# Pool-engine bookkeeping around saving and regathering expert result rows: the one-element tick buffer, its semaphores and the instructions that signal through it

A Trainium2 kernel in raw Bass, reviewed for correctness before it was run.

## The reference

~~~python
import jax, jax.numpy as jnp
from jax import lax
import numpy as np
D_MODEL = 1024
BATCH = 1
SEQ = 256
DEPTH = 2
N_A = DEPTH // 2
N_B = DEPTH - N_A
N_DENSE = (DEPTH + 1) // 2
N_MOE = DEPTH // 2
HEAD_DIM = 128
N_HEADS_A = D_MODEL // HEAD_DIM
N_KV_HEADS_A = 2
GROUP_A = N_HEADS_A // N_KV_HEADS_A
N_IDX_HEADS = 8
IDX_DIM = 64
MAX_TOPK = 256
N_HEADS_B = D_MODEL // HEAD_DIM
ROPE_THETA = 500000.0
ROT_FRAC = 4
Q_BLOCK = 128
NORM_EPS = 1e-6
D_FF = 2816
N_EXPERTS = 8
TOP_K_EXPERTS = 2
A_Q = N_HEADS_A * HEAD_DIM
A_K = N_KV_HEADS_A * HEAD_DIM
A_V = N_KV_HEADS_A * HEAD_DIM
A_QI = N_IDX_HEADS * IDX_DIM
A_KI = IDX_DIM
A_WI = N_IDX_HEADS
A_IN = A_Q + A_K + A_V + A_QI + A_KI + A_WI
A_SPLITS = (A_Q, A_Q + A_K, A_Q + A_K + A_V, A_Q + A_K + A_V + A_QI, A_Q + A_K + A_V + A_QI + A_KI)
KV_B = 2 * N_HEADS_B * HEAD_DIM
kernel_name = "yoco_dsa_stickbreaking_moe_block"
def rms_norm(x, w):
    xf = x.astype(jnp.float32)
    y = xf * lax.rsqrt(jnp.mean(xf * xf, axis=-1, keepdims=True) + NORM_EPS)
    return (y * w.astype(jnp.float32)).astype(x.dtype)
def partial_rope(x, pos):
    d = x.shape[-1]
    r = d // ROT_FRAC
    half = r // 2
    inv = ROPE_THETA ** (-jnp.arange(half, dtype=jnp.float32) * 2.0 / r)
    ang = pos.astype(jnp.float32)[:, None] * inv[None, :]
    shape = (1, pos.shape[0]) + (1,) * (x.ndim - 3) + (half,)
    cos = jnp.cos(ang).reshape(shape).astype(x.dtype)
    sin = jnp.sin(ang).reshape(shape).astype(x.dtype)
    x1, x2, rest = x[..., :half], x[..., half:r], x[..., r:]
    return jnp.concatenate([x1 * cos - x2 * sin, x2 * cos + x1 * sin, rest], axis=-1)
def swiglu(u, w_gate_up, w_down):
    g, up = jnp.split(u @ w_gate_up, 2, axis=-1)
    return (jax.nn.silu(g) * up) @ w_down
def dsa_attention(h, norm_w, w_in, q_norm_w, k_norm_w, w_out):
    B, S, _ = h.shape
    topk = min(MAX_TOPK, S // 4)
    pos = jnp.arange(S)
    u = rms_norm(h, norm_w)
    q, k, v, qi, ki, wi = jnp.split(u @ w_in, A_SPLITS, axis=-1)
    q = q.reshape(B, S, N_KV_HEADS_A, GROUP_A, HEAD_DIM)
    k = k.reshape(B, S, N_KV_HEADS_A, HEAD_DIM)
    v = v.reshape(B, S, N_KV_HEADS_A, HEAD_DIM)
    q = partial_rope(rms_norm(q, q_norm_w), pos)
    k = partial_rope(rms_norm(k, k_norm_w), pos)
    qi = partial_rope(qi.reshape(B, S, N_IDX_HEADS, IDX_DIM), pos)
    ki = partial_rope(ki[:, :, None, :], pos)[:, :, 0, :]
    wi = wi * (N_IDX_HEADS ** -0.5)
    s_idx = jnp.arange(S)
    scale = HEAD_DIM ** -0.5
    gather = jax.vmap(lambda kb, ib: kb[ib])
    def block(i):
        start = i * Q_BLOCK
        t = start + jnp.arange(Q_BLOCK)
        qb = lax.dynamic_slice_in_dim(q, start, Q_BLOCK, axis=1)
        qib = lax.dynamic_slice_in_dim(qi, start, Q_BLOCK, axis=1)
        wib = lax.dynamic_slice_in_dim(wi, start, Q_BLOCK, axis=1)
        causal = s_idx[None, :] <= t[:, None]
        rel = jax.nn.relu(jnp.einsum('bqhd,bsd->bqhs', qib, ki).astype(jnp.float32) * (IDX_DIM ** -0.5))
        score = jnp.einsum('bqhs,bqh->bqs', rel, wib.astype(jnp.float32))
        score = jnp.where(causal[None], score, -jnp.inf)
        _, sel = lax.top_k(score, topk)
        sel_valid = sel <= t[None, :, None]
        k_sel = gather(k, sel)
        v_sel = gather(v, sel)
        logits = jnp.einsum('bqhgd,bqkhd->bqhgk', qb, k_sel).astype(jnp.float32) * scale
        logits = jnp.where(sel_valid[:, :, None, None, :], logits, -jnp.inf)
        p = jax.nn.softmax(logits, axis=-1).astype(v.dtype)
        o = jnp.einsum('bqhgk,bqkhd->bqhgd', p, v_sel)
        return o.reshape(B, Q_BLOCK, A_Q)
    o = lax.map(block, jnp.arange(S // Q_BLOCK))
    o = jnp.transpose(o, (1, 0, 2, 3)).reshape(B, S, A_Q)
    return o @ w_out
def stick_breaking_attention(h, norm_w, w_q, w_out, k_sb, v_sb):
    B, S, _ = h.shape
    u = rms_norm(h, norm_w)
    q = (u @ w_q).reshape(B, S, N_HEADS_B, HEAD_DIM)
    s_idx = jnp.arange(S)
    scale = HEAD_DIM ** -0.5
    def block(i):
        start = i * Q_BLOCK
        t = start + jnp.arange(Q_BLOCK)
        qb = lax.dynamic_slice_in_dim(q, start, Q_BLOCK, axis=1)
        strict = (s_idx[None, :] < t[:, None])[None, None]
        z = jnp.einsum('bqhd,bshd->bhqs', qb, k_sb).astype(jnp.float32) * scale
        log_beta = jax.nn.log_sigmoid(z)
        log_keep = jnp.where(strict, jax.nn.log_sigmoid(-z), 0.0)
        after = lax.cumsum(log_keep, axis=3, reverse=True) - log_keep
        a = jnp.where(strict, jnp.exp(log_beta + after), 0.0)
        o = jnp.einsum('bhqs,bshd->bqhd', a.astype(v_sb.dtype), v_sb)
        return o.reshape(B, Q_BLOCK, N_HEADS_B * HEAD_DIM)
    o = lax.map(block, jnp.arange(S // Q_BLOCK))
    o = jnp.transpose(o, (1, 0, 2, 3)).reshape(B, S, N_HEADS_B * HEAD_DIM)
    return o @ w_out
def moe_ffn(u, router_w, w_gate_up, w_down):
    B, S, D = u.shape
    tok = u.reshape(B * S, D)
    logits = (tok @ router_w).astype(jnp.float32)
    top_vals, top_idx = lax.top_k(logits, TOP_K_EXPERTS)
    gates = jax.nn.softmax(top_vals, axis=-1)
    dense_gates = jnp.sum(jax.nn.one_hot(top_idx, N_EXPERTS, dtype=jnp.float32) * gates[..., None], axis=1)
    y = jnp.zeros_like(tok)
    for e in range(N_EXPERTS):
        y = y + dense_gates[:, e:e + 1].astype(tok.dtype) * swiglu(tok, w_gate_up[e], w_down[e])
    return y.reshape(B, S, D)
def setup_inputs(seed: int = 0) -> dict:
    key = jax.random.key(seed)
    ks = iter(jax.random.split(key, 32))
    def w(shape, fan_in):
        return jax.random.normal(next(ks), shape, jnp.float32) * (fan_in ** -0.5)
    def gain(shape):
        return 1.0 + 0.02 * jax.random.normal(next(ks), shape, jnp.float32)
    return {
        "x": jax.random.normal(next(ks), (BATCH, SEQ, D_MODEL), jnp.float32),
        "a_norm_w": gain((N_A, D_MODEL)),
        "a_w_in": w((N_A, D_MODEL, A_IN), D_MODEL),
        "a_q_norm_w": gain((N_A, HEAD_DIM)),
        "a_k_norm_w": gain((N_A, HEAD_DIM)),
        "a_w_out": w((N_A, A_Q, D_MODEL), A_Q),
        "kv_norm_w": gain((D_MODEL,)),
        "kv_w": w((D_MODEL, KV_B), D_MODEL),
        "b_norm_w": gain((N_B, D_MODEL)),
        "b_w_q": w((N_B, D_MODEL, N_HEADS_B * HEAD_DIM), D_MODEL),
        "b_w_out": w((N_B, N_HEADS_B * HEAD_DIM, D_MODEL), N_HEADS_B * HEAD_DIM),
        "ffn_norm_w": gain((DEPTH, D_MODEL)),
        "dense_w_gate_up": w((N_DENSE, D_MODEL, 2 * D_FF), D_MODEL),
        "dense_w_down": w((N_DENSE, D_FF, D_MODEL), D_FF),
        "moe_router_w": w((N_MOE, D_MODEL, N_EXPERTS), D_MODEL),
        "moe_w_gate_up": w((N_MOE, N_EXPERTS, D_MODEL, 2 * D_FF), D_MODEL),
        "moe_w_down": w((N_MOE, N_EXPERTS, D_FF, D_MODEL), D_FF),
    }
def reference(x, a_norm_w, a_w_in, a_q_norm_w, a_k_norm_w, a_w_out, kv_norm_w, kv_w,
              b_norm_w, b_w_q, b_w_out, ffn_norm_w, dense_w_gate_up, dense_w_down,
              moe_router_w, moe_w_gate_up, moe_w_down):
    B, S, _ = x.shape
    h = x
    k_sb = v_sb = None
    for l in range(DEPTH):
        if l < N_A:
            h = h + dsa_attention(h, a_norm_w[l], a_w_in[l], a_q_norm_w[l], a_k_norm_w[l], a_w_out[l])
        else:
            j = l - N_A
            h = h + stick_breaking_attention(h, b_norm_w[j], b_w_q[j], b_w_out[j], k_sb, v_sb)
        u = rms_norm(h, ffn_norm_w[l])
        if l % 2 == 0:
            h = h + swiglu(u, dense_w_gate_up[l // 2], dense_w_down[l // 2])
        else:
            m = l // 2
            h = h + moe_ffn(u, moe_router_w[m], moe_w_gate_up[m], moe_w_down[m])
        if l == N_A - 1:
            kv = rms_norm(h, kv_norm_w) @ kv_w
            k_sb, v_sb = jnp.split(kv, 2, axis=-1)
            k_sb = k_sb.reshape(B, S, N_HEADS_B, HEAD_DIM)
            v_sb = v_sb.reshape(B, S, N_HEADS_B, HEAD_DIM)
    return h
_drawn_inputs = setup_inputs
def setup_inputs(seed=0):
    import zlib
    import numpy as np
    out = dict(_drawn_inputs(seed))
    spreads = {}
    factors = {'a_q_norm_w': 3.475, 'a_k_norm_w': 3.697, 'kv_norm_w': 2.736, 'b_norm_w': 3.362}
    for name, (base, spread) in spreads.items():
        noise = np.random.default_rng([zlib.crc32(name.encode()), seed]).standard_normal(out[name].shape)
        drawn = base * np.exp(spread * noise) if base else spread * noise
        out[name] = __import__('jax').numpy.asarray(drawn.astype(out[name].dtype))
    for name, factor in factors.items():
        out[name] = (out[name] * factor).astype(out[name].dtype)
    return out
~~~

## The kernel before

This version passed the check below.

Parts that the change does not touch are left out, as marked.

~~~python
import concourse.bass as bass
from concourse import mybir
from concourse.alu_op_type import AluOpType as ALU
from contextlib import ExitStack
P = 128
TOK = 256
NT = TOK // P
DM = 1024
KD = DM // P
HD = 128
NH = 8
NKV = 2
GROUP = NH // NKV
IH, ID = 8, 64
A_IN = 2120
C_K, C_V, C_QI, C_KI, C_WI = 1024, 1280, 1536, 2048, 2112
TOPK = 64
F = 2816
FSTEP = 256
STEPS = F // FSTEP
NEXP = 8
SLOTS = 96
CHUNKS = -(-TOK // SLOTS)
JOBS = NEXP * CHUNKS
RING = 4
EPS = 1e-6
SCALE = HD ** -0.5
NOT_CAUSAL = -1.0e38
TAKEN = -2.0e38
MASKED = -1.0e30
NO_SLOT = -1.0e4
K_ID, K_BEFORE, K_AFTER, K_ONES, K_IMASK, K_SLOT, K_COS, K_SIN = 0, 128, 256, 384, 512, 768, 864, 896
K_EPS, K_ROW = 928, 929
K_END = 945
NORM_A, NORM_F0, NORM_F1, NORM_KV, NORM_B = range(5)
T_IN, T_OUT, T_DENSE = 0, 5, 7
T_BQ, T_BK, T_BV, T_BO = T_DENSE + STEPS, T_DENSE + STEPS + 2, T_DENSE + STEPS + 4, T_DENSE + STEPS + 6
T_MOE = T_BO + 2
GROUPS = (STEPS + 1) // 2
IN_COLS = [(C_QI, 512), (C_KI, 72), (C_K, 512), (0, 512), (512, 512)]
def program(nc, x, a_norm_w, a_w_in, a_q_norm_w, a_k_norm_w, a_w_out, kv_norm_w, kv_w, b_norm_w,
            b_w_q, b_w_out, ffn_norm_w, dense_w_gate_up, dense_w_down, moe_router_w,
            moe_w_gate_up, moe_w_down, consts, out):
    f32, f32r, i32 = mybir.dt.float32, mybir.dt.float32r, mybir.dt.int32
    ACT = mybir.ActivationFunctionType
    AX = mybir.AxisListType
    ctx = ExitStack()
    with ctx:
        def sb(name, shape, dt=f32):
            return ctx.enter_context(nc.sbuf_tensor(name, shape, dt))
        def sem(name):
            return ctx.enter_context(nc.semaphore(name))
        up_ring = sb("up_ring", [P, RING, 4096])
        dn_ring = sb("dn_ring", [P, RING, 2048])
        up_hi = sb("up_hi", [P, 2, 2048], f32r)
        up_lo = sb("up_lo", [P, 2, 2048], f32r)
        dn_hi = sb("dn_hi", [P, 2, DM], f32r)
        dn_lo = sb("dn_lo", [P, 2, DM], f32r)
        cst = sb("cst", [P, K_END])
        h = sb("h", [P, NT, DM])
        u = sb("u", [P, NT, DM])
        uT_hi = sb("uT_hi", [P, KD, TOK], f32r)
        uT_lo = sb("uT_lo", [P, KD, TOK], f32r)
        q_T = sb("q_T", [P, NH, TOK])
        hid_hi = sb("hid_hi", [P, 512], f32r)
        hid_lo = sb("hid_lo", [P, 512], f32r)
        router_hi = sb("router_hi", [P, KD * NEXP], f32r)
        router_lo = sb("router_lo", [P, KD * NEXP], f32r)
        work = sb("work", [P, 6 * 384])
        kT_a = sb("kT_a", [P, NKV, TOK])
        norm_rows = sb("norm_rows", [5 * KD, P])
        nw = sb("nw", [P, 5 * KD])
        qk_w = sb("qk_w", [P, 2, HD])
        router = sb("router", [P, KD, NEXP])
        mean_sq = sb("mean_sq", [P, 4, NT, 2])
        rs = sb("rs", [P, 4, NT])
        one_out = sb("one_out", [1, 1])
        qk_rs = sb("qk_rs", [P, 3, NT, GROUP])
        w_idx = sb("w_idx", [P, NT, IH])
        top8 = sb("top8", [P, NT, 8])
        soft = sb("soft", [P, 3, NT * NH])
        rt = sb("rt", [P, 10, NT, NEXP])
        slot_of = sb("slot_of", [P, NT, JOBS + 1])
        gate_of = sb("gate_of", [P, NT, JOBS + 1])
        n_last_job = sb("n_last_job", [P, 1], i32)
        rows_f = sb("rows_f", [P, 8, NT, NEXP])
        rows_i = sb("rows_i", [P, 2, NT], i32)
        tick = sb("tick", [1, 1])
        y_rows = nc.dram_tensor("y_rows", (JOBS * SLOTS, DM), f32, kind="Internal").ap()
        ident, before, after = cst[:, K_ID:K_ID + P], cst[:, K_BEFORE:K_BEFORE + P], cst[:, K_AFTER:K_AFTER + P]
        ones, imask = cst[:, K_ONES:K_ONES + P], cst[:, K_IMASK:K_IMASK + 2 * P]
        eps = cst[:, K_EPS:K_EPS + 1]
        slot_no = cst[:, K_SLOT:K_SLOT + SLOTS]
        expert_row = cst[:, K_ROW:K_ROW + NT * NEXP].rearrange("p (t e) -> p t e", t=NT)
        cos = cst[:, K_COS:K_COS + 32].rearrange("p (t f) -> p t f", t=NT)
        sin = cst[:, K_SIN:K_SIN + 32].rearrange("p (t f) -> p t f", t=NT)
        pj_rest = work[:, 0:NT * (A_IN - DM)].rearrange("p (t c) -> p t c", t=NT)
        def proj(c, cols):
            return u[:, :, c:c + cols] if c < DM else pj_rest[:, :, c - DM:c - DM + cols]
        scratch = dn_ring[:, :, :].rearrange("p s c -> p (s c)")
        at = [0]
        def take(n):
            at[0] += n
            assert at[0] <= RING * 2048
            return scratch[:, at[0] - n:at[0]]
        space0, space1, spaceT = take(1024), take(2048), take(3072)
        rel0 = space0.rearrange("p (h s) -> p h s", h=IH)
        rel1 = space1.rearrange("p (h s) -> p h s", h=IH)
        prob0 = space0.rearrange("p (h s) -> p h s", h=NH)
        prob1 = space1.rearrange("p (h s) -> p h s", h=NH)
        probT = spaceT.rearrange("p (h c) -> p h c", h=NH)
        sq = spaceT[:, 0:1024]
        rope_tmp = spaceT[:, 1024:2048]
        qiT = spaceT[:, 2048:3072].rearrange("p (j t) -> p j t", j=IH // 2)
        kiT = take(256)
        ki2 = take(256).rearrange("p (t c) -> p t c", t=NT)
        score = [take(128), take(256)]
        bias = [take(128), take(256)]
        at[0] = 0
        kT_b = take(2048).rearrange("p (h t) -> p h t", h=NH)
        v_b = take(2048).rearrange("p (t c) -> p t c", t=NT)
        att = take(3072).rearrange("p (h c) -> p h c", h=NH)
        u_flat = u[:, :, :].rearrange("p t c -> p (t c)")
        def two_heads(v):
            return v.rearrange("p (h c) -> p h c", h=2)
        absz = [two_heads(work[:, 768 * j:768 * j + 768]) for j in range(2)]
        neg = absz
        lb = [two_heads(u_flat[:, 768 * j:768 * j + 768]) for j in range(2)]
        lk = [two_heads(v) for v in (work[:, 1536:2304], take(768))]
        d_silu = work[:, 0:1024].rearrange("p (b f c) -> p b f c", b=2, f=2)
        d_raw = work[:, 1024:2048].rearrange("p (b f c) -> p b f c", b=2, f=2)
        d_hi = hid_hi[:, :].rearrange("p (f c) -> p f c", f=2)
        d_lo = hid_lo[:, :].rearrange("p (f c) -> p f c", f=2)
        m_hid = work[0:SLOTS, 0:1024].rearrange("p (b c) -> p b c", b=2)
        m_pick = work[:, 1536:1536 + NT * SLOTS].rearrange("p (t c) -> p t c", t=NT)
        m_pickT = work[0:SLOTS, 1792:1792 + TOK]
        q_flat = q_T[:, :, :].rearrange("p h t -> p (h t)")
        route_T = work[0:NEXP, 0:TOK]
        m_y = q_flat[0:SLOTS, 0:DM]
        m_u = q_flat[:, DM:DM + KD * SLOTS]
        m_u_hi = uT_hi[:, :, :].rearrange("p k t -> p (k t)")[:, 0:KD * SLOTS]
        m_u_lo = uT_lo[:, :, :].rearrange("p k t -> p (k t)")[:, 0:KD * SLOTS]
        m_hT_hi = hid_hi[:, 0:4 * SLOTS].rearrange("p (f c) -> p f c", f=4)
        m_hT_lo = hid_lo[:, 0:4 * SLOTS].rearrange("p (f c) -> p f c", f=4)
        y_first = u
        y_second = up_ring[:, (T_MOE + 7) % RING, 0:NT * DM].rearrange("p (t c) -> p t c", t=NT)
        pair = [ctx.enter_context(nc.psum_tensor(f"pair{i}", [P, 1024], f32)) for i in range(4)]
        tile_bank = (0, 1, 7)
        bank = [pair[i // 2][:, 512 * (i % 2):512 * (i % 2) + 512] for i in range(8)]
        consts_in, x_in, rows_in, qkw_in, router_in = (sem(n) for n in
            ("consts_in", "x_in", "rows_in", "qkw_in", "router_in"))
        first_in = sem("first_in")
        up_in = [sem(f"up_in{s}") for s in range(RING)]
        dn_in = [sem(f"dn_in{s}") for s in range(RING)]
        up_h, up_l, up_used = sem("up_h"), sem("up_l"), sem("up_used")
        dn_h, dn_l, dn_used = sem("dn_h"), sem("dn_l"), sem("dn_used")
        router_h, router_l = sem("router_h"), sem("router_l")
        nw_ps, nw_done = sem("nw_ps"), sem("nw_done")
        h_done = sem("h_done")
        sumsq, ms_done, root_done, rs_done, u_done = (sem(n) for n in ("sumsq", "ms_done", "root_done", "rs_done", "u_done"))
        uT_ps, uT_h, uT_l = sem("uT_ps"), sem("uT_h"), sem("uT_l")
        proj_ps, proj_sb = sem("proj_ps"), sem("proj_sb")
        idx_roped, idx_T, idx_T_sb = sem("idx_roped"), sem("idx_T"), sem("idx_T_sb")
        idx_qk, rel_done = sem("idx_qk"), sem("rel_done")
        qk_ms, qk_root, qk_rstd, qk_scaled, qk_roped = (sem(n) for n in ("qk_ms", "qk_root", "qk_rstd", "qk_scaled", "qk_roped"))
        qk_T, qk_T_sb = sem("qk_T"), sem("qk_T_sb")
        logits_ps, rowmax_done, exp_done, prob_done = sem("logits_ps"), sem("rowmax_done"), sem("exp_done"), sem("prob_done")
        probT_ps, probT_sb = sem("probT_ps"), sem("probT_sb")
        o_ps, o_h, o_l = sem("o_ps"), sem("o_h"), sem("o_l")
        res_ps = sem("res_ps")
        dve_chain = sem("dve_chain")
        silu_done, hid_raw, hid_h, hid_l = sem("silu_done"), sem("hid_raw"), sem("hid_h"), sem("hid_l")
        bk_sb, bq_sb = sem("bk_sb"), sem("bq_sb")
        z_ps, z_log, keep_raw, keep_done = sem("z_ps"), sem("z_log"), sem("keep_raw"), sem("keep_done")
        after_ps, expo_done, stick_raw, stick_done = sem("after_ps"), sem("expo_done"), sem("stick_raw"), sem("stick_done")
        v_ps, v_sb = sem("v_ps"), sem("v_sb")
        routeT_ps, routeT_sb = sem("routeT_ps"), sem("routeT_sb")
        route_ps, route_top, route_exp, sel_done = sem("route_ps"), sem("route_top"), sem("route_exp"), sem("sel_done")
        rank_ps, jobs_known = sem("rank_ps"), sem("jobs_known")
        e_silu, e_raw, e_hT, e_hT_h, e_hT_l = sem("e_silu"), sem("e_raw"), sem("e_hT"), sem("e_hT_h"), sem("e_hT_l")
        e_y_act, e_y_dve = sem("e_y_act"), sem("e_y_dve")
        e_pick, e_pickT, e_pickT_sb = sem("e_pick"), sem("e_pickT"), sem("e_pickT_sb")
        e_gather, e_u, e_u_h, e_u_l = sem("e_gather"), sem("e_u"), sem("e_u_h"), sem("e_u_l")
        e_scatter, e_added, out_done = sem("e_scatter"), sem("e_added"), sem("out_done")
        y_out, y_saved = sem("y_out"), sem("y_saved")
        y_in_first = [sem(f"y_in_first{t}") for t in range(NT)]
        y_in_second = [sem(f"y_in_second{t}") for t in range(NT)]
        row_step = sem("row_step")
        block = ctx.enter_context(nc.Block())
        def up_tile(n, cols=512):
            return up_ring[:, n % RING, 0:KD * cols].rearrange("p (k c) -> p k c", k=KD)
        def ffn_up(s):
            return up_ring[:, s, :].rearrange("p (k g c) -> p k g c", k=KD, g=2)
        def ffn_dn(s):
            return dn_ring[:, s, :].rearrange("p (b n) -> p b n", b=2)
        def up_arrived(n):
            return 16 * sum(2 if T_DENSE <= m < T_DENSE + STEPS else 1 for m in range(n % RING, n + 1, RING))
        def dn_arrived(n):
            return 16 * (n // RING + 1)
        def job_arrived(first, i, k, before_jobs, transfers):
            slot = [(first + j) % RING for j in range(STEPS)]
            return k * (16 * transfers * slot.count(slot[i])) + (before_jobs + 16 * transfers * slot[:i + 1].count(slot[i]))
        def job_up_arrived(i, k):
            last = max(n for n in range(T_MOE) if n % RING == (T_MOE + i) % RING)
            return job_arrived(T_MOE, i, k, up_arrived(last), 2)
        def job_dn_arrived(i, k):
            last = max(n for n in range(STEPS) if n % RING == (STEPS + i) % RING)
            return job_arrived(STEPS, i, k, dn_arrived(last), 1)
        def job_free(first, i, k):
            last_user = i - RING if i >= RING else max(range(i, STEPS, RING)) - STEPS
            return k * (2 * STEPS) + 2 * (first + last_user + 1)
        FIRST = 3
        DN_LATE = 2
        def tile_cols(i):
            return 512 if i % STEPS < STEPS - 1 else FSTEP
        def hidden_blocks(g):
            return 4 if g % GROUPS < GROUPS - 1 else 2
        def silu_group(i):
            if i == STEPS + 1:
                return GROUPS
            return i // 2 if i % 2 and i <= STEPS else None
        def hidden_group(i):
            if i == STEPS + 2:
                return GROUPS
            return i // 2 - 1 if i % 2 == 0 and 2 <= i <= STEPS + 1 else None
        def job_piece(first, i, p, k):
            return k * (2 * STEPS) + (2 * (first + i) + p)
        def buffer(ring, n, cols):
            return ring[:, n % 2, 0:cols]
        def raw_piece(n, cols=512):
            return up_ring[:, (n // 2) % RING, 4 * cols * (n % 2):4 * cols * (n % 2 + 1)]
        def piece_cols(n):
            return IN_COLS[n // 2][1] if n < 2 * T_OUT else 512
        @block.sync
        def _(sp):
            for t in range(NT):
                sp.dma_start(h[:, t, :], x[0, P * t:P * t + P, :]).then_inc(x_in, 16)
            sp.dma_start(cst[:, :], consts).then_inc(consts_in, 16)
            sp.dma_start(norm_rows[KD * NORM_B:KD * NORM_B + KD, :], b_norm_w[0].rearrange("(k c) -> k c", c=P))\
              .then_inc(rows_in, 16)
            def columns(n, w, c0, cols=512):
                if n >= RING:
                    sp.wait_ge(up_l, 2 * (n - RING + 1))
                src = w.rearrange("(k p) c -> p k c", p=P)[:, :, c0:c0 + cols]
                if n == 0:
                    sp.dma_start(up_tile(n, cols)[:, 0:4, :], src[:, 0:4, :]).then_inc(first_in, 16)
                    sp.dma_start(up_tile(n, cols)[:, 4:8, :], src[:, 4:8, :]).then_inc(up_in[n % RING], 16)
                else:
                    sp.dma_start(up_tile(n, cols), src).then_inc(up_in[n % RING], 16)
            for j, (c, cols) in enumerate(IN_COLS):
                columns(T_IN + j, a_w_in[0], c, cols)
            for j in range(2):
                columns(T_OUT + j, a_w_out[0], 512 * j)
            dup = dense_w_gate_up[0].rearrange("(k p) (g c) -> p k g c", p=P, g=2)
            ddn = dense_w_down[0].rearrange("(b p) n -> p b n", p=P)
            for i in range(STEPS + DN_LATE):
                if i < STEPS:
                    n = T_DENSE + i
                    sp.wait_ge(up_l, 2 * (n - RING + 1))
                    for g in range(2):
                        sp.dma_start(ffn_up(n % RING)[:, :, g, :], dup[:, :, g, FSTEP * i:FSTEP * (i + 1)])\
                          .then_inc(up_in[n % RING], 16)
                m = i - DN_LATE
                if m == 0:
                    sp.wait_ge(o_ps, 2)
                if m >= RING:
                    sp.wait_ge(dn_l, 2 * (m - RING + 1))
                if m >= 0:
                    sp.dma_start(ffn_dn(m % RING), ddn[:, 2 * m:2 * m + 2, :]).then_inc(dn_in[m % RING], 16)
            for first, w, c0 in ((T_BQ, b_w_q[0], 0), (T_BK, kv_w, 0), (T_BV, kv_w, DM), (T_BO, b_w_out[0], 0)):
                for j in range(2):
                    columns(first + j, w, c0 + 512 * j)
            eup = moe_w_gate_up[0].rearrange("e (k p) (g c) -> e p k g c", p=P, g=2)
            edn = moe_w_down[0].rearrange("e (b p) n -> e p b n", p=P)
            def expert_up(i, e):
                s = (T_MOE + i) % RING
# ... lines 277 to 310 left out
            sp.wait_ge(jobs_known, 1)
            last_job = sp.value_load(n_last_job[0:1, 0:1], min_val=NEXP - 1, max_val=JOBS - 1)
            with sp.If(last_job > NEXP - 1):
                for c in range(1, CHUNKS):
                    job(c * NEXP - 1, NEXP - 1, 0)
                    with sp.Fori(0, NEXP - 1) as e:
                        job(e + c * NEXP, e, e + 1)
            job(last_job, NEXP - 1, None, last=True)
            for t in range(NT):
                for half in range(2):
# ... lines 321 to 325 left out
        def _(pe):
# ... lines 327 to 639 left out
            pe.wait_ge(jobs_known, 1)
            last_job = pe.value_load(n_last_job[0:1, 0:1], min_val=NEXP - 1, max_val=JOBS - 1)
            with pe.If(last_job > NEXP - 1):
                with pe.Fori(NEXP - 1, JOBS - 1) as k:
                    job(k)
            job(last_job, last=True)
            pe.wait_ge(e_pickT_sb, 1)
            for half in range(2):
                pe.wait_ge((e_y_act, e_y_dve)[half], last_job + 2)
                c = slice(512 * half, 512 * half + 512)
                pe.matmul(pair[2][:, c], m_pickT[:, 0:P], m_y[:, c], start=True, stop=True).then_inc(e_scatter, 1)
# ... lines 651 to 654 left out
        def _(act):
# ... lines 656 to 884 left out
            act.wait_ge(route_top, 1)
            for t in range(NT):
                e = act.activation(rt[:, 6, t, :], rt[:, 0, t, :], ACT.Exp, bias=rt[:, 9, t, 2:3])
            e.then_inc(route_exp, 1)
            def gathered(k):
                act.wait_ge(e_u, k + 1)
                act.wait_ge(up_used, job_piece(T_MOE, 0, 0, k))
                copy(m_u_hi, m_u).then_inc(e_u_h, 1)
            def dn_step(k, i):
                for p in range(2):
                    if p == 0:
                        act.wait_ge(dn_in[(STEPS + i % STEPS) % RING], job_dn_arrived(i % STEPS, k + i // STEPS))
                    act.wait_ge(dn_used, job_piece(STEPS, i, p - 1, k))
                    copy(buffer(dn_hi, p, DM), ffn_dn((STEPS + i % STEPS) % RING)[:, p, :]).then_inc(dn_h, 1)
            def silu_step(k, g):
                act.wait_ge(up_used, job_piece(T_MOE, STEPS * (g // GROUPS) + 2 * (g % GROUPS), 2, k))
                cols = tile_cols(STEPS * (g // GROUPS) + 2 * (g % GROUPS))
                act.activation(m_hid[:, g % GROUPS % 2, 0:cols], bank[tile_bank[2 * (g % GROUPS) % 3]][0:SLOTS, 0:cols],
                               ACT.Silu).then_inc(e_silu, 1)
            def hidden_step(k, g):
                act.wait_ge(e_hT, k * GROUPS + (g + 1))
                n = hidden_blocks(g)
                copy(m_hT_hi[:, 0:n, :], bank[6][:, 0:n * SLOTS].rearrange("p (f c) -> p f c", f=n)).then_inc(e_hT_h, 1)
            def result(k):
                act.wait_ge(dn_used, job_piece(STEPS, STEPS, 0, k))
                act.wait_ge(y_saved, k + 1)
                copy(m_y[:, 0:512], bank[2][0:SLOTS, :]).then_inc(e_y_act, 1)
            def iteration(k, i, last=False):
                for p in range(2):
                    if i < STEPS or not last:
                        up_half(k, i, p)
                    if i == STEPS and p == 0 and not last:
                        gathered(k + 1)
                if i == STEPS + 2:
                    result(k)
                g = silu_group(i)
                if g is not None and (g < GROUPS or not last):
                    silu_step(k, g)
                if i >= DN_LATE and (i - DN_LATE < STEPS or not last):
                    dn_step(k, i - DN_LATE)
                g = hidden_group(i)
                if g is not None and (g < GROUPS or not last):
                    hidden_step(k, g)
                if i == 7 and last:
                    act.wait_ge(e_pickT, 1)
                    copy(m_pickT, bank[5][0:SLOTS, 0:TOK]).then_inc(e_pickT_sb, 1)
            def job(k, last=False):
                act.activation(one_out[:, :], ones[0:1, 0:1], ACT.Silu)
                for i in range(FIRST, STEPS + FIRST):
                    iteration(k, i, last)
            gathered(0)
            for i in range(1, FIRST):
                iteration(0, i)
            with act.Fori(0, NEXP - 1) as k:
                job(k)
            act.wait_ge(jobs_known, 1)
            last_job = act.value_load(n_last_job[0:1, 0:1], min_val=NEXP - 1, max_val=JOBS - 1)
            with act.If(last_job > NEXP - 1):
                with act.Fori(NEXP - 1, JOBS - 1) as k:
                    job(k)
            job(last_job, last=True)
        @block.gpsimd
        def _(pool):
            mask = before.unsqueeze(1).unsqueeze(1).to_broadcast([P, 2, 2, P])
            def diagonal(v):
                return v.rearrange("p h (b c) -> p h b c", b=3)[:, :, 0:3:2, :]
            def mask_keep(j):
                pool.wait_ge(keep_raw, j + 1)
                pool.tensor_tensor(diagonal(lk[j % 2]), diagonal(lk[j % 2]), mask, ALU.mult).then_inc(keep_done, 1)
            def mask_stick(j):
                pool.wait_ge(stick_raw, j + 1)
                v = diagonal(att[:, 2 * j:2 * j + 2, :])
                pool.tensor_tensor(v, v, mask, ALU.mult).then_inc(stick_done, 1)
            pool.wait_ge(consts_in, 16)
            mask_keep(0)
            mask_keep(1)
            mask_stick(0)
            mask_keep(2)
            mask_stick(1)
            mask_keep(3)
            mask_stick(2)
            mask_stick(3)
            steps = [0]
            def then_next(ins):
                steps[0] += 1
                ins.then_inc(row_step, 1)
                pool.wait_ge(row_step, steps[0])
            def folded(v):
                for n in (4, 2, 1):
                    then_next(pool.tensor_tensor(v[:, :, 0:n], v[:, :, 0:n], v[:, :, n:2 * n], ALU.add))
                return v[:, :, 0:1]
            pool.memset(tick[:, :], 0.0).then_inc(y_saved, 1)
            pool.wait_ge(jobs_known, 1)
            rank, routed, gate, misc = rt[:, 3], rt[:, 5], rt[:, 7], rt[:, 9]
            row, second, first_row, second_row, gate1, gate2, kept, spare = (rows_f[:, j] for j in range(8))
            then_next(pool.tensor_tensor(row, rank, expert_row, ALU.add))
            for c in range(1, CHUNKS):
                then_next(pool.tensor_scalar(spare, rank, SLOTS * c - NO_SLOT, float((NEXP - 1) * SLOTS), ALU.is_ge, ALU.mult))
                then_next(pool.tensor_tensor(row, row, spare, ALU.add))
            then_next(pool.tensor_scalar(second, second, 2.0, None, ALU.is_ge))
            then_next(pool.tensor_tensor(second, second, routed, ALU.mult))
            then_next(pool.tensor_tensor(spare, routed, second, ALU.subtract))
            then_next(pool.tensor_tensor(first_row, row, spare, ALU.mult))
            then_next(pool.tensor_tensor(second_row, row, second, ALU.mult))
            then_next(pool.tensor_tensor(gate1, gate, spare, ALU.mult))
            then_next(pool.tensor_tensor(gate2, gate, second, ALU.mult))
            first_row, second_row, gate1, gate2 = (folded(v) for v in (first_row, second_row, gate1, gate2))
            then_next(pool.tensor_scalar(spare[:, 0, 0:1], misc[:, 0, 6:7], float(SLOTS), float((NEXP - 1) * SLOTS) - NO_SLOT,
                                         ALU.mult, ALU.add))
            then_next(pool.tensor_scalar(kept[:, :, 0:1], second_row, spare[:, 0, 0:1], None, ALU.is_lt))
            then_next(pool.tensor_tensor(gate2, gate2, kept[:, :, 0:1], ALU.mult))
            then_next(pool.tensor_tensor(second_row, second_row, first_row, ALU.subtract))
            then_next(pool.tensor_tensor(second_row, second_row, kept[:, :, 0:1], ALU.mult))
            then_next(pool.tensor_tensor(second_row, second_row, first_row, ALU.add))
            then_next(pool.tensor_scalar(rows_i[:, 0, :].unsqueeze(2), first_row, NO_SLOT, None, ALU.add))
            then_next(pool.tensor_scalar(rows_i[:, 1, :].unsqueeze(2), second_row, NO_SLOT, None, ALU.add))
            def save(k):
                pool.wait_ge(e_y_act, k + 2)
                pool.wait_ge(e_y_dve, k + 2)
                pool.dma_start(y_rows[bass.ds(k * SLOTS, SLOTS), :], m_y).then_inc(y_out, 16)
                pool.wait_ge(y_out, 16 * k + 16)
                pool.memset(tick[:, :], 0.0).then_inc(y_saved, 1)
            with pool.Fori(0, NEXP - 1) as k:
                save(k)
            last_job = pool.value_load(n_last_job[0:1, 0:1], min_val=NEXP - 1, max_val=JOBS - 1)
            with pool.If(last_job > NEXP - 1):
                with pool.Fori(NEXP - 1, JOBS - 1) as k:
                    save(k)
            pool.wait_ge(e_gather, last_job + 1)
            for t in range(NT):
                pool.indirect_dma_start(y_first[:, t, :], None, y_rows, bass.IndirectOffsetOnAxis(rows_i[:, 0, t:t + 1], 0))\
                    .then_inc(y_in_first[t], 16)
            pool.wait_ge(up_l, job_piece(T_MOE, 7, 2, last_job))
            for t in range(NT):
                pool.indirect_dma_start(y_second[:, t, :], None, y_rows, bass.IndirectOffsetOnAxis(rows_i[:, 1, t:t + 1], 0))\
                    .then_inc(y_in_second[t], 16)
        @block.vector
        def _(dve):
            marks = [0]
            def mark(ins):
                marks[0] += 1
                ins.then_inc(dve_chain, 1)
                return marks[0]
            def reads(n):
                dve.wait_ge(dve_chain, n)
            def rstd(n, t):
                dve.wait_ge(sumsq, 4 * n + NT + t + 1)
                dve.scalar_tensor_tensor(rs[:, n, t:t + 1], mean_sq[:, n, t, 0:1], EPS, mean_sq[:, n, t, 1:2], ALU.add, ALU.add)\
                   .then_inc(ms_done, 1)
                dve.wait_ge(root_done, NT * n + t + 1)
                return dve.reciprocal(rs[:, n, t:t + 1], rs[:, n, t:t + 1])
            def normalise(n):
                for t in range(NT):
                    reads(mark(rstd(n, t)))
                    dve.tensor_scalar(u[:, t, :], h[:, t, :], rs[:, n, t:t + 1], None, ALU.mult).then_inc(u_done, 1)
            def up_piece(n):
                cols = piece_cols(n)
                dve.wait_ge(up_h, n + 1)
                dve.tensor_tensor(buffer(up_lo, n, 4 * cols), raw_piece(n, cols), buffer(up_hi, n, 4 * cols).bitcast(f32),
                                  ALU.subtract).then_inc(up_l, 1)
            def dn_piece(n):
                dve.wait_ge(dn_h, n + 1)
                dve.tensor_tensor(buffer(dn_lo, n, DM), ffn_dn((n // 2) % RING)[:, n % 2, :],
                                  buffer(dn_hi, n, DM).bitcast(f32), ALU.subtract).then_inc(dn_l, 1)
            def uT_part(m, norm):
                for b in range(4):
                    dve.wait_ge(uT_h, 4 * m + b + 1)
                    for k in (2 * b, 2 * b + 1):
                        c = 256 * (k % 2)
                        last = dve.scalar_tensor_tensor(uT_lo[:, k, :], bank[4 + b][:, c:c + TOK],
                                                        nw[:, KD * norm + k:KD * norm + k + 1],
                                                        uT_hi[:, k, :].bitcast(f32), ALU.mult, ALU.subtract)
                    last.then_inc(uT_l, 1)
            def output_part(n, ps):
                dve.wait_ge(o_h, n + 1)
                c = slice(4 * (n % 2), 4 * (n % 2) + 4)
                dve.tensor_tensor(uT_lo[:, c, :], pair[ps][:, :].rearrange("p (i t) -> p i t", i=4),
                                  uT_hi[:, c, :].bitcast(f32), ALU.subtract).then_inc(o_l, 1)
            def add_residual(first_bank, tile0, res0):
                for half in range(2):
                    for t in range(NT):
                        if t == 0:
                            dve.wait_ge(res_ps, res0 + half + 1)
                        else:
                            dve.wait_ge(up_used, 2 * (tile0 + half + 1))
                        c = slice(512 * half, 512 * half + 512)
                        dve.tensor_tensor(h[:, t, c], h[:, t, c], bank[first_bank + 2 * t + half], ALU.add).then_inc(h_done, 1)
            def rope(v, half, step):
                n = v.shape[2]
                shape = [P, NT, n, half]
                c = cos[:, :, 0:16:step].unsqueeze(2).to_broadcast(shape)
                s = sin[:, :, 0:16:step].unsqueeze(2).to_broadcast(shape)
                tmp = rope_tmp
                t1, t2, t3, t4 = (tmp[:, 256 * j:256 * j + NT * n * half].rearrange("p (t n f) -> p t n f", t=NT, n=n)
                                  for j in range(4))
                x1, x2 = v[:, :, :, 0:half], v[:, :, :, half:2 * half]
                dve.tensor_tensor(t1, x1, c, ALU.mult)
                dve.tensor_tensor(t2, x2, s, ALU.mult)
                dve.tensor_tensor(t3, x2, c, ALU.mult)
                reads(mark(dve.tensor_tensor(t4, x1, s, ALU.mult)))
                dve.tensor_tensor(x1, t1, t2, ALU.subtract)
                return dve.tensor_tensor(x2, t3, t4, ALU.add)
            dve.wait_ge(nw_ps, 1)
            dve.tensor_copy(nw[:, :], bank[0][:, 0:5 * KD]).then_inc(nw_done, 1)
            dve.wait_ge(nw_done, 1)
            uT_part(0, NORM_A)
            up_piece(0)
            up_piece(1)
            for t in range(NT):
                rstd(0, t).then_inc(rs_done, 1)
            for n in range(2, 6):
                up_piece(n)
            dve.wait_ge(proj_sb, 4)
            reads(mark(rope(proj(C_QI, C_WI - C_QI).rearrange("p t (n d) -> p t n d", d=ID), ID // 8, 2)))
            for t in range(NT):
                dve.tensor_copy(ki2[:, t, :].rearrange("p (r d) -> p r d", r=2),
                                proj(C_KI, ID)[:, t, :].unsqueeze(1).to_broadcast([P, 2, ID]))
            dve.tensor_scalar(w_idx[:, :, :], proj(C_WI, IH), IH ** -0.5, None, ALU.mult).then_inc(idx_roped, 1)
            up_piece(6)
            up_piece(7)
            def qk_reciprocal(g):
                dve.wait_ge(qk_root, g + 1)
                v = qk_rs[:, g, :, 0:(2 if g == 0 else 4)]
                dve.reciprocal(v, v).then_inc(qk_rstd, 1)
            def qk_rotate(g):
# ... lines 1110 to 1357 left out
            def result(k):
                dve.wait_ge(dn_used, job_piece(STEPS, STEPS, 0, k))
                dve.wait_ge(y_saved, k + 1)
                dve.tensor_copy(m_y[:, 512:1024], bank[3][0:SLOTS, :]).then_inc(e_y_dve, 1)
            def iteration(k, i, last=False):
# ... lines 1363 to 1400 left out
            with dve.Fori(0, NEXP - 1) as k:
                job(k)
            last_job = dve.value_load(n_last_job[0:1, 0:1], min_val=NEXP - 1, max_val=JOBS - 1)
            with dve.If(last_job > NEXP - 1):
                with dve.Fori(NEXP - 1, JOBS - 1) as k:
                    job(k)
            job(last_job, last=True)
            add_scattered(last_job, 0)
            add_scattered(last_job, 1)
def shape_constants():
    import numpy as np
# ... lines 1412 to 1420 left out
    c[:, K_ROW:K_ROW + NT * NEXP] = SLOTS * np.tile(np.arange(NEXP), NT)
# ... lines 1422 to 1426 left out
_INS = ["x", "a_norm_w", "a_w_in", "a_q_norm_w", "a_k_norm_w", "a_w_out", "kv_norm_w", "kv_w", "b_norm_w",
        "b_w_q", "b_w_out", "ffn_norm_w", "dense_w_gate_up", "dense_w_down", "moe_router_w",
        "moe_w_gate_up", "moe_w_down"]
def kernel(**inputs):
# ... lines 1431 to 1436 left out
    args = [nc.dram_tensor(name, a.shape, mybir.dt.from_np(a.dtype), kind="ExternalInput").ap()
            for name, a in arrays.items()]
    args.append(nc.dram_tensor("out_0", (1, TOK, DM), mybir.dt.float32, kind="ExternalOutput").ap())
# ... lines 1440 to 1442 left out
~~~

## The change

The Pool engine spills the result rows of every expert job before the last to DRAM, tells ScalarE and VectorE when `m_y` may be overwritten, and finally gathers two saved rows for each token. The change makes the signalling instruction a read-modify-write of `tick` instead of a repeated memset, so successive signals form a data chain ordered by `y_saved`. It also places one such instruction ahead of each group of indirect gathers, with a new semaphore `tick_done` ordering the last two. Row arithmetic, transfers and increment totals are meant to stay as they were.

~~~diff
--- before.py
+++ after.py
@@ -84,9 +84,9 @@
         gate_of = sb("gate_of", [P, NT, JOBS + 1])
         n_last_job = sb("n_last_job", [P, 1], i32)
         rows_f = sb("rows_f", [P, 8, NT, NEXP])
         rows_i = sb("rows_i", [P, 2, NT], i32)
-        tick = sb("tick", [1, 1])
+        tick = sb("tick", [1, 1])[:, :]
         y_rows = nc.dram_tensor("y_rows", (JOBS * SLOTS, DM), f32, kind="Internal").ap()
         ident, before, after = cst[:, K_ID:K_ID + P], cst[:, K_BEFORE:K_BEFORE + P], cst[:, K_AFTER:K_AFTER + P]
         ones, imask = cst[:, K_ONES:K_ONES + P], cst[:, K_IMASK:K_IMASK + 2 * P]
         eps = cst[:, K_EPS:K_EPS + 1]
@@ -181,9 +181,9 @@
         e_y_act, e_y_dve = sem("e_y_act"), sem("e_y_dve")
         e_pick, e_pickT, e_pickT_sb = sem("e_pick"), sem("e_pickT"), sem("e_pickT_sb")
         e_gather, e_u, e_u_h, e_u_l = sem("e_gather"), sem("e_u"), sem("e_u_h"), sem("e_u_l")
         e_scatter, e_added, out_done = sem("e_scatter"), sem("e_added"), sem("out_done")
-        y_out, y_saved = sem("y_out"), sem("y_saved")
+        y_out, y_saved, tick_done = sem("y_out"), sem("y_saved"), sem("tick_done")
         y_in_first = [sem(f"y_in_first{t}") for t in range(NT)]
         y_in_second = [sem(f"y_in_second{t}") for t in range(NT)]
         row_step = sem("row_step")
         block = ctx.enter_context(nc.Block())
@@ -972,9 +972,9 @@
             def folded(v):
                 for n in (4, 2, 1):
                     then_next(pool.tensor_tensor(v[:, :, 0:n], v[:, :, 0:n], v[:, :, n:2 * n], ALU.add))
                 return v[:, :, 0:1]
-            pool.memset(tick[:, :], 0.0).then_inc(y_saved, 1)
+            pool.memset(tick, 0.0).then_inc(y_saved, 1)
             pool.wait_ge(jobs_known, 1)
             rank, routed, gate, misc = rt[:, 3], rt[:, 5], rt[:, 7], rt[:, 9]
             row, second, first_row, second_row, gate1, gate2, kept, spare = (rows_f[:, j] for j in range(8))
             then_next(pool.tensor_tensor(row, rank, expert_row, ALU.add))
@@ -1001,21 +1001,26 @@
             def save(k):
                 pool.wait_ge(e_y_act, k + 2)
                 pool.wait_ge(e_y_dve, k + 2)
                 pool.dma_start(y_rows[bass.ds(k * SLOTS, SLOTS), :], m_y).then_inc(y_out, 16)
+                pool.wait_ge(y_saved, k + 1)
                 pool.wait_ge(y_out, 16 * k + 16)
-                pool.memset(tick[:, :], 0.0).then_inc(y_saved, 1)
+                pool.tensor_tensor(tick, tick, tick, ALU.mult).then_inc(y_saved, 1)
             with pool.Fori(0, NEXP - 1) as k:
                 save(k)
             last_job = pool.value_load(n_last_job[0:1, 0:1], min_val=NEXP - 1, max_val=JOBS - 1)
             with pool.If(last_job > NEXP - 1):
                 with pool.Fori(NEXP - 1, JOBS - 1) as k:
                     save(k)
+            pool.wait_ge(y_saved, last_job + 1)
             pool.wait_ge(e_gather, last_job + 1)
+            pool.tensor_tensor(tick, tick, tick, ALU.mult).then_inc(tick_done, 1)
             for t in range(NT):
                 pool.indirect_dma_start(y_first[:, t, :], None, y_rows, bass.IndirectOffsetOnAxis(rows_i[:, 0, t:t + 1], 0))\
                     .then_inc(y_in_first[t], 16)
             pool.wait_ge(up_l, job_piece(T_MOE, 7, 2, last_job))
+            pool.wait_ge(tick_done, 1)
+            pool.tensor_tensor(tick, tick, tick, ALU.mult)
             for t in range(NT):
                 pool.indirect_dma_start(y_second[:, t, :], None, y_rows, bass.IndirectOffsetOnAxis(rows_i[:, 1, t:t + 1], 0))\
                     .then_inc(y_in_second[t], 16)
         @block.vector
~~~

## The check

The check is the build for the chip, then a run in the instruction-level simulator with its race detector on. The run must end, and the outputs must be finite and agree with the reference within bounds. The ways it can end:

A. it passes
B. a data race: two accesses to the same memory (SBUF, PSUM or DRAM) that nothing orders, a PSUM bank conflict among them
C. a semaphore race: a wait that different increments can meet, or an increment or clear that is not ordered with a wait and can change what the wait sees
D. deadlock or hang: instructions wait on each other for ever, whether the build finds the cycle, the simulator stops, or the run times out
E. NaN or inf turns up in an output or on the way
F. wrong values: finite, but they differ from the reference by more than the check allows
G. a read of memory that was never written or still holds another tile's data, or an access out of bounds
H. the build refuses the kernel: no space, an operand or instruction that the hardware rules do not allow, or a check of the builder such as low-precision accumulation
I. the chip stops the program with an error

## The review, before the run

**Read and write of `tick`.** The old memsets only wrote it; the new `pool.tensor_tensor(tick, tick, tick, ALU.mult)` also reads it. The Trainium skill's GPSIMD page says a Pool instruction is not made safe against the previous one by program order alone, so each link needs a wait.
- First link: `pool.memset(tick, 0.0).then_inc(y_saved, 1)` takes `y_saved` to 1. `save(0)` waits for `k + 1` = 1 before it multiplies.
- Inside the loops, the multiply in `save(k)` takes `y_saved` from k+1 to k+2, and `save(k+1)` waits for k+2. Each read is behind exactly the previous write.
- The fixed `Fori` gives k = 0..6, which leaves `y_saved` at 8. With `last_job` = 7, `pool.wait_ge(y_saved, last_job + 1)` asks for 8, the final increment.
- CHUNKS is ceil(256/96) = 3, so JOBS = 24. The conditional loop adds k = 7..22, which brings the total to 24. With `last_job` = 23 the wait asks for 24, again the final increment.
- The loop structure on TensorE, ScalarE and VectorE admits only 7 or 23: the conditional loop always runs to JOBS-1, and `job(last_job, last=True)` follows it.
- The multiply before the first gathers raises `tick_done` to 1. `pool.wait_ge(tick_done, 1)` precedes the last multiply. That one signals nobody, and nothing touches `tick` afterwards.

**Semaphore counts for others.** ScalarE and VectorE wait in `result(k)` for `y_saved` ≥ k+1. The total and the meaning of each increment are unchanged: it still follows `pool.wait_ge(y_out, 16 * k + 16)`, so `m_y` is overwritten only after its DMA has landed. Pool is the only visible incrementer of `y_saved`, and consecutive increments are now chained by its own waits. `tick_done` has one increment and one wait.

**Deadlock.** The new wait in `save(k)` is met by an instruction that Pool issued before it. It sits after `dma_start`, so the transfer is already out. The wait after the conditional loop is also met only by Pool's earlier work. No new cross-engine cycle appears.

**Gathers.** `pool.wait_ge(e_gather, last_job + 1)` still precedes the writes into `y_first`, which is `u`. `pool.wait_ge(up_l, job_piece(T_MOE, 7, 2, last_job))` still precedes the writes into `y_second`. A multiply now stands between wait and DMA, but both are in Pool's own stream, and the DMA reads nothing the multiply writes. The gathers do not need `tick_done`. All saved `y_rows` are behind the `y_out` waits, and `rows_i` is behind the `row_step` waits.

**Build.** `sb("tick", [1, 1])[:, :]` is an access pattern, which `memset` and `tensor_tensor` already take elsewhere. The operands are f32, [1, 1], start at partition 0 and lie in SBUF. Exact in-place use on Pool already occurs in `mask_stick`. About 107 semaphores are visible, under the 256 on the core, of which some are reserved. The wait expressions `k + 1` and `last_job + 1` have the same form as existing ones.

**Uninitialised data and numerics.** `tick` is zeroed before the first read, and 0 × 0 stays 0. It feeds no output. Results are numerically those of the passing version.

**Least trusted place.** The stretch after the conditional loop deserves the least trust: the register-valued `last_job + 1` must equal the true number of increments on both branches, and a multiply now separates the `e_gather` wait from the DMA it guards. Both counts come out exactly, and the wait stays ahead of the DMA in Pool's stream.

Chances: A 91%, B 3%, C 2%, D 1%, E 0.5%, F 0.5%, G 0.5%, H 1%, I 0.5%.

Forecast: A

## The result

The version passed the check.

## An earlier try

An earlier version of this change failed with a data race:

~~~text
RaceCondition: Single-core race (core 0)
READ(tick) without proper synchronization with prior op WRITE(tick) which is Pool instruction #60, but this READ is only synchronized with Pool instructions through #58.
Prior Instruction I-7188 :  PL TensorTensor wait:S[y_out]>=R[Pool_tmp_7185] out=[dt.float32@tick_set:[[1, 1], [1, 1]]] in=[dt.float32@tick_set:[[1, 1], [1, 1]], dt.float32@tick_set:[[1, 1], [1, 1]]] op=AluOpType.mult  update:S[y_saved]++1
Current Instruction I-7231 :  PL TensorTensor wait:S[e_gather]>=R[Pool_tmp_7227] out=[dt.float32@tick_set:[[1, 1], [1, 1]]] in=[dt.float32@tick_set:[[1, 1], [1, 1]], dt.float32@tick_set:[[1, 1], [1, 1]]] op=AluOpType.mult  update:S[y_saved]++1
~~~

From that version to this one:

~~~diff
--- before.py
+++ after.py
@@ -176,19 +176,19 @@
         v_ps, v_sb = sem("v_ps"), sem("v_sb")
         routeT_ps, routeT_sb = sem("routeT_ps"), sem("routeT_sb")
         route_ps, route_top, route_exp, sel_done = sem("route_ps"), sem("route_top"), sem("route_exp"), sem("sel_done")
         rank_ps, jobs_known = sem("rank_ps"), sem("jobs_known")
         e_silu, e_raw, e_hT, e_hT_h, e_hT_l = sem("e_silu"), sem("e_raw"), sem("e_hT"), sem("e_hT_h"), sem("e_hT_l")
         e_y_act, e_y_dve = sem("e_y_act"), sem("e_y_dve")
         e_pick, e_pickT, e_pickT_sb = sem("e_pick"), sem("e_pickT"), sem("e_pickT_sb")
         e_gather, e_u, e_u_h, e_u_l = sem("e_gather"), sem("e_u"), sem("e_u_h"), sem("e_u_l")
         e_scatter, e_added, out_done = sem("e_scatter"), sem("e_added"), sem("out_done")
-        y_out, y_saved = sem("y_out"), sem("y_saved")
+        y_out, y_saved, tick_done = sem("y_out"), sem("y_saved"), sem("tick_done")
         y_in_first = [sem(f"y_in_first{t}") for t in range(NT)]
         y_in_second = [sem(f"y_in_second{t}") for t in range(NT)]
         row_step = sem("row_step")
         block = ctx.enter_context(nc.Block())
         def up_tile(n, cols=512):
             return up_ring[:, n % RING, 0:KD * cols].rearrange("p (k c) -> p k c", k=KD)
         def ffn_up(s):
             return up_ring[:, s, :].rearrange("p (k g c) -> p k g c", k=KD, g=2)
         def ffn_dn(s):
@@ -996,34 +996,35 @@
             then_next(pool.tensor_tensor(second_row, second_row, first_row, ALU.subtract))
             then_next(pool.tensor_tensor(second_row, second_row, kept[:, :, 0:1], ALU.mult))
             then_next(pool.tensor_tensor(second_row, second_row, first_row, ALU.add))
             then_next(pool.tensor_scalar(rows_i[:, 0, :].unsqueeze(2), first_row, NO_SLOT, None, ALU.add))
             then_next(pool.tensor_scalar(rows_i[:, 1, :].unsqueeze(2), second_row, NO_SLOT, None, ALU.add))
             def save(k):
                 pool.wait_ge(e_y_act, k + 2)
                 pool.wait_ge(e_y_dve, k + 2)
                 pool.dma_start(y_rows[bass.ds(k * SLOTS, SLOTS), :], m_y).then_inc(y_out, 16)
+                pool.wait_ge(y_saved, k + 1)
                 pool.wait_ge(y_out, 16 * k + 16)
                 pool.tensor_tensor(tick, tick, tick, ALU.mult).then_inc(y_saved, 1)
             with pool.Fori(0, NEXP - 1) as k:
                 save(k)
             last_job = pool.value_load(n_last_job[0:1, 0:1], min_val=NEXP - 1, max_val=JOBS - 1)
             with pool.If(last_job > NEXP - 1):
                 with pool.Fori(NEXP - 1, JOBS - 1) as k:
                     save(k)
+            pool.wait_ge(y_saved, last_job + 1)
             pool.wait_ge(e_gather, last_job + 1)
-            pool.tensor_tensor(tick, tick, tick, ALU.mult).then_inc(y_saved, 1)
-            pool.wait_ge(y_saved, last_job + 2)
-            pool.tensor_tensor(tick, tick, tick, ALU.mult)
+            pool.tensor_tensor(tick, tick, tick, ALU.mult).then_inc(tick_done, 1)
             for t in range(NT):
                 pool.indirect_dma_start(y_first[:, t, :], None, y_rows, bass.IndirectOffsetOnAxis(rows_i[:, 0, t:t + 1], 0))\
                     .then_inc(y_in_first[t], 16)
             pool.wait_ge(up_l, job_piece(T_MOE, 7, 2, last_job))
+            pool.wait_ge(tick_done, 1)
             pool.tensor_tensor(tick, tick, tick, ALU.mult)
             for t in range(NT):
                 pool.indirect_dma_start(y_second[:, t, :], None, y_rows, bass.IndirectOffsetOnAxis(rows_i[:, 1, t:t + 1], 0))\
                     .then_inc(y_in_second[t], 16)
         @block.vector
         def _(dve):
             marks = [0]
             def mark(ins):
                 marks[0] += 1
~~~

## Which parts matter

Each of these was run through the same check:

- the change without its part at lines 976 to 976 (from `pool.memset(tick[:, :], 0.0).then_inc(y_saved, 1)`) of the kernel before: passed the check
- the change without its part at lines 1005 to 1006 (from `pool.wait_ge(y_out, 16 * k + 16)`) of the kernel before: passed the check

## Why

`tick` now carries a chain. A memset writes it, each `save(k)` multiplies it in place, and two more multiplies stand before the two groups of gathers. Three stretches need an order.

**After the loops.** This is the riskiest place, and the earlier try failed here. It went from the loops to `pool.wait_ge(e_gather, last_job + 1)` and then multiplied. The detector reported a read of `tick` ordered only "through #58", while the multiply in `save` that had written it was Pool instruction #60. The message identifies that writer by its `S[y_out]` wait and its increment of `y_saved`.

The final version puts `pool.wait_ge(y_saved, last_job + 1)` ahead of that multiply. The count is exact. The opening memset gives 1, and each save gives one more.
- With `last_job` = 7, saves 0 to 6 bring `y_saved` to 8, and the wait asks for 8.
- With `last_job` = 23, saves 0 to 22 bring it to 24, and the wait asks for 24.

Asking for `last_job + 2` here would hang, because nothing in the visible code takes `y_saved` past `last_job + 1` (not run). Asking for `last_job` would leave the last save's write unordered again (not run).

**Between saves.** `pool.wait_ge(y_saved, k + 1)` orders each multiply after the previous one. The visible code also has a longer path. ScalarE's `result(k)` runs `act.wait_ge(y_saved, k + 1)` before it increments `e_y_act`, and VectorE does the same with `e_y_dve`. Pool's `save(k)` starts with `pool.wait_ge(e_y_act, k + 2)` and the matching wait on `e_y_dve`. If those counts include one increment before `result(0)`, which would lie in the lines left out, the previous save's signal is already covered.

Two runs agree with this. The earlier try multiplied in `save` without the new wait, and the reported race was the one after the loops. The run with lines 1005 to 1006 restored, meaning the memset and no `y_saved` wait in `save`, passed. That longer path ends with the last save: nothing Pool waits on afterwards depends on `result(last_job)` in the visible code. This is why `e_gather` alone fell short.

**Before the second gathers.** The first post-loop multiply increments `tick_done`, and `pool.wait_ge(tick_done, 1)` precedes the last multiply. One increment meets one wait. In the earlier try the corresponding last multiply had no wait on the unsignalled multiply before it. The report names an earlier pair, so that second gap is read from the code and not shown by a run.

**The rest.** The handover of `m_y` is unchanged: the increment of `y_saved` still follows `pool.wait_ge(y_out, 16 * k + 16)`. Values cannot change, because the memset starts `tick` at 0.0, zero times zero stays zero, and no output reads it. Writing `tick` as an access pattern is only notation; restoring `tick[:, :]` at line 976 also passed.

**Not settled.** No run removes only the wait in `save` while keeping its multiply with all the other waits, and none removes only the `tick_done` wait.

## On a chip

No chip run is shown. The Trainium skill's GPSIMD page warns of stale reads where a Pool instruction reads partitions that a different core wrote just before; `tick` is a single element on partition 0, so one core handles it, and the kernel now waits on semaphores in any case. What remains open is whichever branch of the conditional loop, taken or skipped, the inputs did not exercise, and the real timing of the DMAs, on which nothing is shown.

## The review in hindsight

The forecast was right. The deciding step was counting `y_saved` to its end on both branches: "With `last_job` = 7, `pool.wait_ge(y_saved, last_job + 1)` asks for 8, the final increment." That is the very edge the earlier try lacked, and the review also named the stretch after the conditional loop as least trusted.

Two points were weaker. The review cited the GPSIMD page for the claim that "each link needs a wait". That page speaks of partitions written by a different core, while `tick` occupies one partition; the detector's message in the earlier try supports the need for a wait after the loops, the page does not.

The review also did not follow `result(k)` back into `save`. The waits `act.wait_ge(y_saved, k + 1)` and `pool.wait_ge(e_y_act, k + 2)` suggest that the links between saves were ordered already, and that new waits mattered from the end of the loops on.

## What to carry to other kernels

When a write-only signalling instruction becomes one that also reads its buffer, find what orders each read after the last write, on the same engine too: the detector here refused a Pool read of a Pool write that no wait covered. Check the first use after a loop separately. Handshakes with other engines can order the trips among themselves and still say nothing about the last trip, so the use there needs a wait that covers the last trip on every branch (here, one for the final count) or an explicit drain.
